# A change to a kernel

A Trainium2 kernel in raw Bass. Each change is traced through the code before it is run; then its result is given, and at the end why.

## The inputs

From the reference program:

~~~python
D_MODEL = 1024
BATCH = 1
SEQ = 128
DEPTH = 2
DEC_BATCH = 1
DEC_SEQ = 512
PAST_LEN = 128
GRID_W = 64
HEAD_DIM = 64
N_RET_HEADS = 8
N_NA_HEADS = 8
RET_WIDTH = N_RET_HEADS * HEAD_DIM
NA_WIDTH = N_NA_HEADS * HEAD_DIM
MIX_WIDTH = RET_WIDTH + NA_WIDTH
IN_WIDTH = 4 * RET_WIDTH + 3 * NA_WIDTH
D_FF = 2816
CONV_W = 3
CHUNK = 128
NA_KH_MAX = 8
NA_KW = 16
NA_QB = 16
NA_KB = 2 * NA_KW
ATTN_QBLOCK = 128
ROPE_BASE = 10000.0
EPS = 1e-6
NEG_INF = -1e9
kernel_name = "hymba_retention_natten_prefix_dit"
_drawn_inputs = setup_inputs
def setup_inputs(seed: int = 0) -> dict:
    key = jax.random.key(seed)
    ks = jax.random.split(key, 24)
    f32 = jnp.float32
    def nrm(k, shape, scale):
        return scale * jax.random.normal(k, shape, f32)
    decay_base = jnp.log(jnp.power(2.0, 5.0 + jnp.arange(N_RET_HEADS, dtype=f32)) - 1.0)
    return {
        'x_prompt': nrm(ks[0], (BATCH, SEQ, D_MODEL), 1.0),
        'x_sample': nrm(ks[1], (DEC_BATCH, DEC_SEQ, D_MODEL), 1.0),
        'c': nrm(ks[2], (DEC_BATCH, D_MODEL), 1.0),
        'cache_na_k': nrm(ks[3], (DEC_BATCH, DEPTH, PAST_LEN, N_NA_HEADS, HEAD_DIM), 1.0),
        'cache_na_v': nrm(ks[4], (DEC_BATCH, DEPTH, PAST_LEN, N_NA_HEADS, HEAD_DIM), 1.0),
        'state_ret_fwd': nrm(ks[5], (DEC_BATCH, DEPTH, N_RET_HEADS, HEAD_DIM, HEAD_DIM), 0.5),
        'state_ret_bwd': nrm(ks[6], (DEC_BATCH, DEPTH, N_RET_HEADS, HEAD_DIM, HEAD_DIM), 0.5),
        'c_ctx': nrm(ks[7], (D_MODEL,), 1.0),
        'ada_w': nrm(ks[8], (DEPTH, D_MODEL, 6 * D_MODEL), 0.5 * D_MODEL ** -0.5),
        'ada_b': nrm(ks[9], (DEPTH, 6 * D_MODEL), 0.02),
        'g_pre_mix': 1.0 + nrm(ks[10], (DEPTH, D_MODEL), 0.05),
        'g_post_mix': 1.0 + nrm(ks[11], (DEPTH, D_MODEL), 0.05),
        'g_pre_ffn': 1.0 + nrm(ks[12], (DEPTH, D_MODEL), 0.05),
        'g_post_ffn': 1.0 + nrm(ks[13], (DEPTH, D_MODEL), 0.05),
        'w_in': nrm(ks[14], (DEPTH, D_MODEL, IN_WIDTH), D_MODEL ** -0.5),
        'ret_decay_fwd': decay_base + nrm(ks[15], (DEPTH, N_RET_HEADS), 0.1),
        'ret_decay_bwd': decay_base + nrm(ks[16], (DEPTH, N_RET_HEADS), 0.1),
        'na_rpb': nrm(ks[17], (DEPTH, N_NA_HEADS, 2 * NA_KH_MAX - 1, 2 * NA_KW - 1), 0.5),
        'w_out': nrm(ks[18], (DEPTH, MIX_WIDTH, D_MODEL), MIX_WIDTH ** -0.5),
        'w_up': nrm(ks[19], (DEPTH, D_MODEL, 2 * D_FF), D_MODEL ** -0.5),
        'conv_w': nrm(ks[20], (DEPTH, CONV_W, 2 * D_FF), CONV_W ** -0.5),
        'conv_b': nrm(ks[21], (DEPTH, 2 * D_FF), 0.02),
        'w_down': nrm(ks[22], (DEPTH, D_FF, D_MODEL), D_FF ** -0.5),
    }
def setup_inputs(seed=0):
    import zlib
    import numpy as np
    out = dict(_drawn_inputs(seed))
    spreads = {}
    factors = {'state_ret_fwd': 8.0, 'state_ret_bwd': 8.0, 'conv_b': 5.187}
    for name, (base, spread) in spreads.items():
        noise = np.random.default_rng([zlib.crc32(name.encode()), seed]).standard_normal(out[name].shape)
        drawn = base * np.exp(spread * noise) if base else spread * noise
        out[name] = jnp.asarray(drawn.astype(out[name].dtype))
    for name, factor in factors.items():
        out[name] = (out[name] * factor).astype(out[name].dtype)
    return out
~~~

## The kernel

This version passes the check below. Parts that the changes do not touch are left out, as marked.

~~~python
from contextlib import ExitStack
import numpy as np
import concourse.bass as bass
from concourse import mybir
F32 = mybir.dt.float32
F32R = mybir.dt.float32r
ACT = mybir.ActivationFunctionType
ALU = mybir.AluOpType
AX = mybir.AxisListType
P = 128
D = 1024
DEPTH = 2
CTX = 128
LAT = 512
TOK = CTX + LAT
NT = TOK // P
TH = 2 * P
# ... lines 18 to 22 left out
HP = H // 2
F = 2816
KD = D // P
KF = F // P
W = 512
NB_IN = 7
W_IN_COL = [0, 1, 2, 3, 6, 5, 4]
B_TOK = 5
# ... lines 31 to 41 left out
ADA_FIRST = 2 * KD
# ... lines 43 to 82 left out
GROUPS = HP + 1
PAIRS = [(g, i) for g in range(GROUPS) for i in range(NQB)]
NPU = len(PAIRS)
# ... lines 86 to 107 left out
def build(nc, t):
    with ExitStack() as ctx:
# ... lines 110 to 117 left out
        ident = sb("ident", [P, P])
# ... lines 119 to 148 left out
        aT_hi = sb("aT_hi", [P, KD, TOK], F32R)
# ... lines 150 to 152 left out
        aT_lo = sb("aT_lo", [P, KD, TOK], F32R)
        with ExitStack() as s:
# ... lines 155 to 159 left out
            sg = sb("sg", [P, NT, W], F32, s)
# ... lines 161 to 191 left out
        bank = [ctx.enter_context(nc.psum_tensor(f"bank{i}", [P, 512], F32)) for i in range(8)]
# ... lines 193 to 232 left out
        kq_T = counted("kq_T", 2 * HP)
# ... lines 234 to 252 left out
        ret_done = counted("ret_done", NT)
        bias_done = counted("bias_done", HP)
        mix_tp = counted("mix_tp", NT + GROUPS)
        mix_hi = counted("mix_hi", NT + GROUPS)
        mix_lo = counted("mix_lo", NT + GROUPS)
        na_s = counted("na_s", 2 * NPU)
        na_m = counted("na_m", 2 * NPU)
        na_e = counted("na_e", 2 * NPU)
        na_t = counted("na_t", NPU)
        na_p = counted("na_p", NPU)
        na_av = counted("na_av", NPU)
# ... lines 264 to 284 left out
        na_v = nc.dram_tensor("na_v", [DEPTH, TOK, W], F32, kind="Internal").ap()
        block = ctx.enter_context(nc.Block())
        def at(s_, layer, n):
            return layer * PER[s_] + (n + PRIME[s_] + LEAD[s_])
# ... lines 289 to 299 left out
        def in_bank(b, tt):
            return (4, 5, 6, 7, 0)[tt] if b >= 3 else (NT * b + tt) % 7
# ... lines 302 to 309 stand in the diff
        RET_BANKS = (1, 2)
        RET_OUT = 3
# ... lines 312 to 318 left out
        def _(sp_):
# ... lines 320 to 330 left out
            for dst, src in [(ident[:], t["ident"]), (x[:, 0, :], t["xp"]),
                             (x[:, 1:3, :], t["xs"][0:2 * P, :].rearrange("(i p) d -> p i d", p=P))]:
                sp_.dma_start(dst, src).then_inc(x_in, 16)
# ... lines 334 to 338 left out
            for dst, src in [(rope[:], t["rope"]), (dist[:], t["dist"]), (qpos[:], t["qpos"]),
                             (kpos[:], t["kpos"]), (masks[:], t["masks"])]:
                sp_.dma_start(dst, src).then_inc(const_in, 16)
            for layer in range(DEPTH):
                lay = slice(layer, layer + 1)
                for dst, src in [(dec[:, 0, :], t["dec_f"][lay].to_broadcast([P, H])),
# ... lines 345 to 348 left out
                    sp_.dma_start(dst, src).then_inc(par_in, 16)
# ... lines 350 to 363 left out
                sp_.wait_ge(ret_done, at(ret_done, layer, NT))
                sp_.dma_start(vt[:, 0].rearrange("p h d -> p (h d)"), na_v[layer, 0:P]).then_inc(v_moved, 16)
                for g in range(NG):
                    p0, tile = (DH * ((g + 1) % 2), (g + 1) // 2) if 0 < g < NG - 1 else (DH * (g // (NG - 1)), NT - 1)
                    sp_.dma_start(vt[p0:p0 + DH, tile].rearrange("p h d -> p (h d)"),
                                  na_v[layer, P:TOK].rearrange("(r g c) n -> g r c n", g=NG, c=CG)[g]).then_inc(v_moved, 16)
                stream(layer, BIAS_ROUND + 3, BIAS_ROUND + 5)
                sp_.wait_ge(kq_T, at(kq_T, layer, HP))
                sp_.dma_start(t["nk"][lay].rearrange("o p (a q) -> (o p) a q", a=HP), kT[:, :, 0:P]).then_inc(kv_out, 16)
                stream(layer, BIAS_ROUND + 5, ROUNDS)
            for tt in range(NT):
                sp_.wait_ge(x_done, DEPTH * 2 * NT + NT + tt + 1)
                dst = t["yp"] if tt == 0 else t["ys"][(tt - 1) * P:tt * P, :]
                sp_.dma_start(dst, x[:, tt, :]).then_inc(y_out, 16)
# ... lines 378 to 382 left out
        def _(pool):
# ... lines 384 to 390 left out
            for layer in range(DEPTH):
# ... lines 392 to 396 left out
                for dst, tt in ((kdc[:], 0), (kdf[:, 0], 2), (kdf[:, 1], 3)):
                    decayed(dst, tt, 0).then_inc(kd_done, 1)
# ... lines 399 to 436 left out
        def toks(tt):
            return slice(tt * P, (tt + 1) * P)
# ... lines 439 to 446 left out
        def blk(ap):
            return ap.rearrange("p (a q) -> p a q", a=4)
# ... lines 449 to 455 left out
        def _(act):
# ... lines 457 to 461 left out
            def split_hi(g, layer):
                s, n = stream_of(g), width(g)
                act.wait_ge(*full(s, layer))
                act.wait_ge(w_used, at(w_used, layer, g - 3))
                act.activation(w_hi[:, g % 4, 0:n], raw[:, s % 4, 0:n], ACT.Copy).then_inc(hi_done, 1)
# ... lines 467 to 473 left out
            def scaled(w, tt, layer):
# ... lines 475 to 478 left out
                act.activation(xn[:, i % 2, :], x[:, tt, :], ACT.Copy, scale=rstd[:, tt:tt + 1]).then_inc(norm_x, 1)
# ... lines 480 to 491 left out
            def high(w, tt, layer):
# ... lines 493 to 495 left out
                act.activation(aT_hi[:, :, toks(tt)], tf[:, i % 2], ACT.Copy).then_inc(norm_hi, 1)
            def decay_factors(layer):
                act.wait_ge(lg_step, at(lg_step, layer, LG_ALL))
                act.wait_ge(par_in, at(par_in, layer, PER[par_in]))
                act.activation(sst[0:DH, 0], st0[0:DH], ACT.Copy)
                act.activation(sst[DH:P, NC - 1], st0[DH:P], ACT.Copy)
# ... lines 502 to 504 left out
            def decay_tables(layer):
                for a in range(HP):
                    for d in range(2):
                        i_ = act.activation(qexp[:, a, d, :], qpos[:, d, :], ACT.Exp, scale=lgp[:, d, a:a + 1])
# ... lines 509 to 519 stand in the diff
            def centred_squares(i, layer):
# ... lines 521 to 529 stand in the diff
                    act.wait_ge(kv_out, at(kv_out, layer, 32))
                    act.wait_ge(v_saved, at(v_saved, layer, 16))
                act.activation(dst[:, a, 0:P], lo[:, 0:P], ACT.Copy, scale=scale)
                for r0, r1, src in ((0, 2, lo[:, P:TH]), (2, ROWS, hi[:, 0:TOK - TH])):
                    if b == B_TOK:
                        out = dst[:, a, P:TOK].rearrange("p (g r c) -> p g r c", g=NG, c=CG)[:, :, r0:r1, :]
                        i_ = act.activation(out, key_order(src), ACT.Copy, scale=scale)
                    else:
                        out = dst[:, a, P:TOK].rearrange("p (j r c) -> p j r c", j=NQB, c=CB)[:, :, r0:r1, :]
                        i_ = act.activation(out, query_order(src), ACT.Copy, scale=scale)
                i_.then_inc(kq_T, 1)
# ... lines 541 to 564 left out
            def turn_ffn(layer):
                for tt in range(NT):
                    tile_squares(0, 1, tt, layer)
                    if tt == 4:
                        split_hi(W_UP0 + 1, layer)
# ... lines 570 to 573 left out
                    if tt == 3:
                        split_hi(W_UP0, layer)
                    row_squares(1, tt, layer)
                    scaled(1, tt, layer)
                split_hi(W_UP0 + 2, layer)
                high(1, NT - 2, layer)
                split_hi(W_UP0 + 3, layer)
                modulate(1, NT - 1, layer)
                high(1, NT - 1, layer)
            def turn_mix(layer):
                split_hi(0, layer + 1)
                split_hi(1, layer + 1)
                for tt in range(NT):
                    if tt == 2:
                        high(0, 0, layer + 1)
                        split_hi(2, layer + 1)
                    tile_squares(1, 1, tt, layer)
                    if tt == 2:
                        split_hi(3, layer + 1)
# ... lines 593 to 607 left out
            for tt in range(NT):
                modulate(0, tt, 0)
                high(0, tt, 0)
                if tt == 0:
                    for g in range(4):
                        split_hi(g, 0)
                if tt + 2 < NT:
                    scaled(0, tt + 2, 0)
            act.wait_ge(const_in, 16 * 5)
            for layer in range(DEPTH):
# ... lines 618 to 629 stand in the diff
                                    tt = (i + 1) % NT
                                    act.wait_ge(gn_step, at(gn_step, layer, i + 1))
                                    act.activation(gn[:, 3, tt, :], gn[:, 2, tt, :], ACT.Sqrt, bias=eps[:],
                                                   scale=1.0 / DH).then_inc(gn_std, 1)
# ... lines 634 to 639 stand in the diff
                            act.wait_ge(st_mm, at(st_mm, layer, 1))
                            act.activation(stt[:], bank[ST_BANK][:], ACT.Copy).then_inc(st_done, 1)
                    for tt in range(NT):
# ... lines 643 to 648 left out
                        if b == 3:
                            act.activation(sg[:, tt, :], src, ACT.Silu).then_inc(in_copied, 1)
                            continue
                        dst = vt[:, tt].rearrange("p h d -> p (h d)") if b == 2 else vn[:, tt, :]
                        act.activation(dst, src, ACT.Copy).then_inc(in_copied, 1)
                    split_hi(4 * (b + 1) + 3, layer)
                    if b == 1:
                        decay_factors(layer)
# ... lines 657 to 666 stand in the diff
                        n = width_of(PAIRS[i])
                        for e in range(2):
                            act.wait_ge(na_m, at(na_m, layer, 2 * i + e + 1))
                            src, scale = (bank[NA_S[i % 2][e]][:, 0:P], 1.0) if g == HP else (sp[:, i % 2, e, 0:n], -1.0)
                            act.activation(sp[:, i % 2, e, 0:n], src, ACT.Exp, bias=nmax[:, i % 2, e:e + 1], scale=scale,
                                           accum_out=esum[:, g % 2, 2 * jb + e:2 * jb + e + 1]).then_inc(na_e, 1)
                    if 1 <= i < NPU + 1:
                        u = i - 1
                        n = P * len(spans_of(PAIRS[u]))
                        act.wait_ge(na_t, at(na_t, layer, u + 1))
                        if u >= 2:
                            act.wait_ge(na_av, at(na_av, layer, u - 1))
                        for e in range(2):
                            e_ = act.activation(pt[:, u % 2, e, 0:n], bank[NA_T[e]][:, 0:n], ACT.Copy)
                        e_.then_inc(na_p, 1)
                    if i == 18:
                        act.wait_ge(mod_done, at(mod_done, layer, MOD_ALL - 1))
                        store_gates(0, layer)
                    if i >= 6 and i % 4 == 2:
                        g = (i - 6) // 4
                        act.wait_ge(mix_tp, at(mix_tp, layer, NT + g + 1))
                        src = bank[NA_O[g % 2]][:]
                        if g == HP:
                            act.activation(aT_hi[:, HP:KD, 0:P], blk(src), ACT.Copy).then_inc(mix_hi, 1)
                        else:
                            act.activation(query_order(aT_hi[:, HP + g, P:TOK]),
                                           src.rearrange("p (j r c) -> p j r c", j=NQB, c=CB), ACT.Copy).then_inc(mix_hi, 1)
                act.wait_ge(mix_lo, at(mix_lo, layer, NT + GROUPS))
                load_gates(0, gb_mix, layer)
                for g in range(W_OUT0 + 4, W_OUT0 + 7):
                    split_hi(g, layer)
                half_squares(0, 0, layer)
                split_hi(W_OUT0 + 7, layer)
# ... lines 700 to 703 left out
                with act.Fori(0, KF // 2) as j:
# ... lines 705 to 707 left out
                    for c in range(4):
# ... lines 709 to 711 left out
                        act.activation(cv[:, c, 0:TH], bank[c][:, 0:TH], ACT.Identity, bias=bias_, scale=tap(1, c, j, layer))
                        act.activation(cv[:, c, TH:TOK], bank[4 + c][:, 0:TOK - TH], ACT.Identity, bias=bias_,
                                       scale=tap(1, c, j, layer)).then_inc(tap_mid, 1)
                        act.wait_ge(raw_full[c], at(raw_full[c], layer, 16 * (j + (S_UP0 // 4 + 2))))
                        act.activation(w_hi[:, c, :], raw[:, c, :], ACT.Copy).then_inc(hi_done, 1)
# ... lines 717 to 719 left out
                for gi in range(G_DOWN):
                    if 2 <= gi and gi + 2 < G_DOWN:
                        split_hi(W_DOWN0 + gi + 2, layer)
# ... lines 723 to 725 left out
                    for kt in DOWN_KT[n][i]:
# ... lines 727 to 730 left out
                        act.activation(m_hi[:, kt % 4, :], m[:, kt, :], ACT.Copy).then_inc(mhi_done, 1)
# ... lines 732 to 736 left out
        def _(dve):
            def split_lo(g, layer):
                s, n = stream_of(g), width(g)
                dve.wait_ge(hi_done, at(hi_done, layer, g + 1))
                dve.tensor_tensor(w_lo[:, g % 4, 0:n], raw[:, s % 4, 0:n], w_hi[:, g % 4, 0:n].bitcast(F32),
                                  ALU.subtract).then_inc(raw_free[s % 4], 1)
# ... lines 743 to 747 left out
            def ada(col, layer):
                s = stream_ada(col)
                dve.wait_ge(*full(s, layer))
                n = col - ADA_FIRST if col >= ADA_FIRST else col + ADA - ADA_FIRST
                dve.wait_ge(ada_part, at(ada_part, layer, n))
                ada_products(col, raw[:, s % 4, :], s % 4, 0.0 if col < ADA_FIRST else
                             par[:, layer * NPAR + C_AB + col:layer * NPAR + C_AB + col + 1])
# ... lines 755 to 772 left out
            def low(w, tt, layer):
# ... lines 774 to 777 left out
                dve.tensor_tensor(aT_lo[:, :, toks(tt)], tf[:, i % 2], aT_hi[:, :, toks(tt)].bitcast(F32),
                                  ALU.subtract).then_inc(norm_lo, 1)
            def mod_pre(layer, bias_in_place):
                p = layer * NPAR
                if bias_in_place:
                    dve.wait_ge(ada_part, at(ada_part, layer - 1, ADA))
                    dve.wait_ge(*freed(stream_ada(ADA_FIRST - 1), layer - 1))
# ... lines 785 to 874 left out
            def chunk_state(s, layer):
# ... lines 876 to 879 left out
                parts = [(slice(0, DH), s - 1, s), (slice(DH, P), NC - s, NC - 1 - s)]
# ... lines 881 to 890 left out
            def weigh_scores(c, layer):
                for e in range(2):
# ... lines 893 to 897 left out
                    dve.tensor_tensor(pr[:, c % 2, e], blk(bank[RET_BANKS[e]][:]), dtab[:, e],
                                      ALU.mult).then_inc(ret_p, 1)
            def retention_block(layer):
                split_lo(16, layer)
                chunk_state(1, layer)
                split_lo(17, layer)
                decay_queries(0, layer)
                chunk_state(2, layer)
                split_lo(18, layer)
# ... lines 907 to 909 left out
                split_lo(19, layer)
                weigh_scores(1, layer)
            def retention(layer):
                for c in range(3):
                    split_lo(20 + c, layer)
# ... lines 915 to 918 left out
                    if c:
                        ada(ADA_FIRST + 5 + c, layer)
                split_lo(23, layer)
                centre(3, layer)
                for col in range(ADA_FIRST + 8, ADA_FIRST + 11):
                    ada(col, layer)
                centre(NC, layer)
                group_sums(layer)
                split_lo(24, layer)
            def centre(i, layer):
# ... lines 929 to 932 left out
                dve.wait_ge(gn_sum, at(gn_sum, layer, 2 * i + 1))
                dve.tensor_scalar(gn[:, 1, tt, :], gn[:, 0, tt, :], -1.0 / DH, None, ALU.mult).then_inc(gn_sum, 1)
# ... lines 935 to 940 stand in the diff
                    dve.wait_ge(gn_sq, at(gn_sq, layer, i + 1))
                    dve.tensor_reduce(gn[:, 2, tt, :], tm[:, tt, :].rearrange("p (h d) -> p h d", h=H), AX.X,
                                      ALU.add).then_inc(gn_step, 1)
            def group_norm(layer):
                for i in range(NT):
# ... lines 946 to 954 left out
                    dve.tensor_tensor(sg[:, tt, :], vt[:, tt].rearrange("p h d -> p (h d)"), sg[:, tt, :], ALU.mult).then_inc(ret_done, 1)
# ... lines 956 to 970 left out
            def turn_ffn(layer):
                for tt in range(NT):
                    post_tile(0, tt, layer)
                    if tt == 3:
                        split_lo(W_UP0, layer)
                    if tt >= 2:
                        low(1, tt - 2, layer)
                    if tt == 4:
                        split_lo(W_UP0 + 1, layer)
# ... lines 980 to 982 left out
                split_lo(W_UP0 + 2, layer)
                low(1, NT - 2, layer)
                split_lo(W_UP0 + 3, layer)
                modulate(1, NT - 1, layer)
                low(1, NT - 1, layer)
            def turn_mix(layer):
                mod_pre(layer + 1, True)
                split_lo(0, layer + 1)
                split_lo(1, layer + 1)
                for tt in range(NT):
                    if tt == 2:
                        low(0, 0, layer + 1)
                        split_lo(2, layer + 1)
# ... lines 996 to 1028 left out
            for tt in range(NT):
# ... lines 1030 to 1032 left out
                if tt == 0:
                    split_lo(0, 0)
                low(0, tt, 0)
                if tt == 0:
                    for g in range(1, 4):
                        split_lo(g, 0)
# ... lines 1039 to 1041 left out
            for layer in range(DEPTH):
# ... lines 1043 to 1048 left out
                split_lo(4, layer)
                split_lo(5, layer)
                rotate(0, (3, 4), layer)
                split_lo(6, layer)
                split_lo(7, layer)
                split_lo(8, layer)
                ada(ADA_FIRST, layer)
                ada(ADA_FIRST + 1, layer)
                split_lo(9, layer)
                decays(layer)
                split_lo(10, layer)
                rotate(1, range(NT), layer)
                split_lo(11, layer)
                for q in (0, 2):
                    split_lo(12 + q, layer)
                    split_lo(13 + q, layer)
                    ada(ADA_FIRST + q + 2, layer)
                    ada(ADA_FIRST + q + 3, layer)
                retention_block(layer)
                retention(layer)
                split_lo(25, layer)
                group_norm(layer)
                for g in range(26, 31):
                    if g in (26, 27, 29, 30):
                        col = ADA_FIRST + 11 + 2 * (g - 26 - g // 29)
# ... lines 1074 to 1085 stand in the diff
                        if g < HP and jb == 0:
                            dve.wait_ge(bias_done, at(bias_done, layer, g + 1))
                        dve.wait_ge(na_s, at(na_s, layer, 2 * i + 2))
                        if i >= 2:
                            dve.wait_ge(na_t, at(na_t, layer, i - 1))
                        for e in range(2):
                            src, n = bank[NA_S[i % 2][e]], width_of(PAIRS[i])
                            if g == HP:
                                dve.tensor_reduce(nmax[:, i % 2, e:e + 1], src[:, 0:P], AX.X, ALU.max,
                                                  negate=True).then_inc(na_m, 1)
                            else:
                                c0 = keys_of(jb)[0]
                                dve.tensor_tensor_reduce(sp[:, i % 2, e, 0:n], src[:, 0:n], bias[:, 2 * g + e, c0:c0 + n],
                                                         -1.0, BIG, ALU.add, ALU.min, nmax[:, i % 2, e:e + 1]).then_inc(na_m, 1)
                    if i in (3, 5, 7, 9, 11):
                        ada(ADA_FIRST + 19 + (i - 3) // 2, layer)
                    if i == 14:
                        dve.wait_ge(*freed(stream_ada(ADA_MIX - 1), layer))
                        times_gain(4 * KD, C_GF, 1.0, layer).then_inc(mod_done, 1)
                        times_gain(2 * KD, C_PM, 0.0, layer).then_inc(mod_done, 1)
                    if i >= 5 and i % 4 == 1:
# ... lines 1107 to 1111 left out
                        if g >= 2:
                            dve.wait_ge(mix_tp, at(mix_tp, layer, NT + g - 1))
# ... lines 1114 to 1116 left out
                    if i >= 6 and i % 4 == 2:
                        g = (i - 6) // 4
                        dve.wait_ge(mix_hi, at(mix_hi, layer, NT + g + 1))
                        src = bank[NA_O[g % 2]][:]
                        if g == HP:
                            dve.tensor_tensor(aT_lo[:, HP:KD, 0:P], blk(src), aT_hi[:, HP:KD, 0:P].bitcast(F32),
                                              ALU.subtract).then_inc(mix_lo, 1)
                        else:
                            dve.tensor_tensor(query_order(aT_lo[:, HP + g, P:TOK]),
                                              src.rearrange("p (j r c) -> p j r c", j=NQB, c=CB),
                                              query_order(aT_hi[:, HP + g, P:TOK].bitcast(F32)),
                                              ALU.subtract).then_inc(mix_lo, 1)
                for g, n in ((0, 3), (1, 3), (2, 2)):
                    split_lo(W_OUT0 + 4 + g, layer)
                    for col in range(ADA_MIX + 3 * g, ADA_MIX + 3 * g + n):
                        ada(col, layer)
# ... lines 1133 to 1135 left out
                split_lo(W_OUT0 + 7, layer)
                turn_ffn(layer)
                with dve.Fori(0, KF // 2) as j:
                    for c in range(4):
                        t_ = cv[:, c, :]
                        dve.wait_ge(tap_mid, at(tap_mid, layer, 4 * j + c + 1))
                        for lo, ps_, n in ((0, bank[c], CTX - 1), (CTX, bank[c], TH - CTX), (TH, bank[4 + c], TOK - TH - 1)):
                            dve.scalar_tensor_tensor(t_[:, lo + 1:lo + 1 + n], ps_[:, lo - (TH if lo >= TH else 0):lo - (TH if lo >= TH else 0) + n], tap(0, c, j, layer),
                                                     t_[:, lo + 1:lo + 1 + n], ALU.mult, ALU.add).then_inc(tap_left, 1)
                        dve.wait_ge(tap_left, at(tap_left, layer, 12 * j + 3 * c + 3))
                        for lo, ps_, n in ((1, bank[c], CTX - 1), (CTX + 1, bank[c], TH - CTX - 1), (TH, bank[4 + c], TOK - TH)):
                            i_ = dve.scalar_tensor_tensor(t_[:, lo - 1:lo - 1 + n], ps_[:, lo - (TH if lo >= TH else 0):lo - (TH if lo >= TH else 0) + n], tap(2, c, j, layer),
                                                          t_[:, lo - 1:lo - 1 + n], ALU.mult, ALU.add)
                        i_.then_inc(conv_done, 1)
                        dve.wait_ge(hi_done, at(hi_done, layer, 4 * j + (W_UP0 + 4 + c + 1)))
                        dve.tensor_tensor(w_lo[:, c, :], raw[:, c, :], w_hi[:, c, :].bitcast(F32),
                                          ALU.subtract).then_inc(raw_free[c], 1)
# ... lines 1153 to 1157 left out
                for gi in range(G_DOWN):
# ... lines 1159 to 1166 left out
                    for kt in DOWN_KT[n][i]:
# ... lines 1168 to 1171 left out
                        dve.tensor_tensor(m_lo[:, kt % 4, :], m[:, kt, :], m_hi[:, kt % 4, :].bitcast(F32),
                                          ALU.subtract).then_inc(mlo_done, 1)
# ... lines 1174 to 1179 left out
        def _(pe):
# ... lines 1181 to 1212 left out
            def first_block(tt, layer):
                pe.wait_ge(norm_lo, at(norm_lo, layer, tt + 1))
                for q in range(4):
                    if tt == 0:
                        pe.wait_ge(*freed(stream_of(q), layer))
                    for kk in range(2):
                        k = 2 * q + kk
                        i_ = mm3(bank[tt][:], aT_hi[:, k, toks(tt)], aT_lo[:, k, toks(tt)],
# ... lines 1221 to 1226 left out
            def qk_transposes(b, tts, layer):
                pe.wait_ge(rope_done, at(rope_done, layer, NT * b + max(tts[-1] + 1, 4)))
                for tt in tts:
                    n = NT * qk_blocks.index(b) + tt
# ... lines 1231 to 1233 left out
                    for a in range(HP):
                        i_ = pe.transpose(out[:, a * P:(a + 1) * P], tm[:, tt, a * P:(a + 1) * P], ident[:])
                    i_.then_inc(qk_tp, 1)
            def bank_free(b, tt, layer):
# ... lines 1238 to 1246 left out
                if tt < 2 and b - 2 in qk_blocks:
                    pe.wait_ge(qk_T, at(qk_T, layer, NT * qk_blocks.index(b - 2) + NT))
# ... lines 1249 to 1255 left out
            def kq_granule(b, a, layer):
                g, j = 4 * b + a, HP * (b - B_TOK) + a
# ... lines 1258 to 1260 left out
                    if j == 2:
                        pe.wait_ge(ret_p, at(ret_p, layer, 2 * NT))
# ... lines 1263 to 1270 stand in the diff
                        pe.matmul(out, wl, aT_hi[:, k, tok], start=k == 0, stop=False)
                    for out, tok in outs:
                        pe.matmul(out, wh, aT_lo[:, k, tok], start=False, stop=False)
                    for out, tok in outs:
                        i_ = pe.matmul(out, wh, aT_hi[:, k, tok], start=False, stop=k == KD - 1)
                i_.then_inc(w_used, 1)
            def in_granule(b, q, layer):
                g = 4 * b + q
                pe.wait_ge(*freed(stream_of(g), layer))
                for tt in range(NT):
                    if q == 0:
                        bank_free(b, tt, layer)
                    out, tok = bank[in_bank(b, tt)], slice(tt * P, (tt + 1) * P)
                    for kk in range(2):
                        k = 2 * q + kk
                        i_ = mm3(out[:], aT_hi[:, k, tok], aT_lo[:, k, tok],
# ... lines 1287 to 1292 left out
            def ret_scores(c, layer):
                tok = slice(P + P * c, 2 * P + P * c) if c < NC else slice(0, P)
# ... lines 1295 to 1298 left out
                for a in range(HP):
                    for e in range(2):
                        part = slice(DH * e, DH * (e + 1))
# ... lines 1302 to 1318 left out
            def ret_values(c, layer):
# ... lines 1320 to 1326 left out
                for h in range(H):
                    hs, a = halves[h]
                    part = slice(hs, hs + DH)
# ... lines 1330 to 1334 left out
            def ret_ctx_states(layer):
                pe.wait_ge(in_copied, at(in_copied, layer, NT))
                pe.wait_ge(kd_done, at(kd_done, layer, 4))
                for d in range(2):
                    for h in range(H):
                        kd = tm[:, 0, :].rearrange("p (h d) -> p h d", h=H) if d else kdc[:]
# ... lines 1341 to 1346 stand in the diff
                    pe.wait_ge(na_m, at(na_m, layer, 2 * u - 2))
                if u >= 2 and PAIRS[u - 2][0] == HP:
                    pe.wait_ge(na_e, at(na_e, layer, 2 * u - 2))
                outs = [bank[i] for i in NA_S[u % 2]]
                rows = [slice(DH * e, DH * (e + 1)) for e in range(2)]
                if g == HP:
                    for e in range(2):
                        pe.matmul(outs[e][:, 0:P], qT[rows[e], jb, 0:P], kT[rows[e], jb, 0:P],
                                  start=True, stop=True).then_inc(na_s, 1)
                    return
                _, n = keys_of(jb)
                g0 = max(2 * jb - 1, 0)
                c_loc, c_ctx = (0, n) if jb == 0 else (P, 0)
                q_ = [qT[rows[e], g, P + P * jb:2 * P + P * jb] for e in range(2)]
                for e in range(2):
                    pe.matmul(outs[e][:, c_ctx:c_ctx + P], q_[e], ctx_kT[rows[e], g, :], start=True, stop=True)
                for e in range(2):
                    pe.matmul(outs[e][:, c_loc:c_loc + n], q_[e], kT[rows[e], g, P + DH * g0:P + DH * g0 + n],
                              start=True, stop=True).then_inc(na_s, 1)
            def na_transposes(u, layer):
# ... lines 1367 to 1369 left out
                for e in range(2):
                    for i, (c0, p0, n, tile) in enumerate(spans_of(PAIRS[u])):
                        i_ = pe.transpose(bank[NA_T[e]][:, i * P:(i + 1) * P], sp[:, u % 2, e, c0 - p0:c0 - p0 + P], ident[:])
                i_.then_inc(na_t, 1)
            def na_values(u, layer):
                g, jb = PAIRS[u]
                pe.wait_ge(na_p, at(na_p, layer, u + 1))
                if jb == 0 and g >= 2:
                    pe.wait_ge(mix_lo, at(mix_lo, layer, NT + g - 1))
                spans = spans_of(PAIRS[u])
                for e in range(2):
                    h = 2 * (jb if g == HP else g) + e
                    out = bank[NA_O[g % 2]][:, (2 * jb + e) * DH:(2 * jb + e + 1) * DH]
                    for i, (c0, p0, n, tile) in enumerate(spans):
# ... lines 1384 to 1387 left out
            def na_outputs(g, layer):
                pe.wait_ge(na_n, at(na_n, layer, g + 1))
                for i in range(NQB):
                    i_ = pe.transpose(bank[NA_O[g % 2]][:, i * P:(i + 1) * P], nao[:, g % 2, i * P:(i + 1) * P], ident[:])
                i_.then_inc(mix_tp, 1)
            def second_half(tt, qs, layer):
                tok = toks(tt)
# ... lines 1395 to 1412 left out
            def up_product(c, halves_, k, last):
                wh, wl = w_hi[:, c, k * P:(k + 1) * P], w_lo[:, c, k * P:(k + 1) * P]
                outs = [(bank[c + 4 * i][:, 0:(TH, TOK - TH)[i]], slice(TH * i, (TH, TOK)[i])) for i in halves_]
                for out, tok in outs:
                    pe.matmul(out, wl, aT_hi[:, k, tok], start=k == 0, stop=False)
                for out, tok in outs:
                    pe.matmul(out, wh, aT_lo[:, k, tok], start=False, stop=False)
                for out, tok in outs:
                    i_ = pe.matmul(out, wh, aT_hi[:, k, tok], start=False, stop=k == KD - 1)
# ... lines 1422 to 1432 left out
            for layer in range(DEPTH):
                for b in range(1, B_TOK):
                    in_granule(b, 0, layer)
                    post = b - 1 in qk_blocks
# ... lines 1437 to 1466 left out
                for b in range(B_TOK, NB_IN):
                    for a in range(HP):
# ... lines 1469 to 1494 stand in the diff
                    if i >= 6 and i % 4 == 2:
                        na_outputs((i - 6) // 4, layer)
                for q in range(4):
                    g = W_OUT0 + q
                    pe.wait_ge(*freed(stream_of(g), layer))
                    if q == 2:
                        pe.wait_ge(mix_lo, at(mix_lo, layer, NT + GROUPS))
                    for tt in range(NT):
                        tok = slice(tt * P, (tt + 1) * P)
                        for kk in range(2):
                            k = 2 * q + kk
                            i_ = mm3(bank[tt][:], aT_hi[:, k, tok], aT_lo[:, k, tok],
# ... lines 1507 to 1537 left out
                for n in range(2):
# ... lines 1539 to 1545 left out
                    def down_tile(i, tt):
                        kts = DOWN_KT[n][i]
                        for kk, kt in enumerate(kts):
                            q = kt % 4
                            tok = slice(tt * P, (tt + 1) * P)
# ... lines 1551 to 1670 left out
~~~

## The check

Each version is built for the chip and then run in the instruction-level simulator with its race detector on. The run must end, and the outputs must be finite and agree with the reference within bounds. A version can fail by a data race, a semaphore race, a deadlock, NaN or inf, wrong values, a read of memory that it has not written, or a refusal by the build. The simulator fills memory that was never written with NaN and refuses most reads of bytes that still belong to an earlier tile.

## Change 1, to the kernel above

~~~diff
--- before.py
+++ after.py
@@ -302,8 +302,9 @@
         def qk_bank(b, tt):
             return in_bank(b, 3) if tt % 2 else 7
         qk_blocks = [0, 1]
-        MIX_BANKS = [4, 5, 6, 7, 4]
-        KQ_BANKS = [(4, 5), (6, 7), (0, 1), (2, 3)]
+        MIX_TILES = (1, 2, 3, 4, 0)
+        MIX_BANKS = [6, 7, 6, 7, 6]
+        KQ_BANKS = [(4, 5), (6, 7), (0, 1), (2, 3), (4, 5), (0, 1), (2, 3), (4, 5)]
         NA_S = [(0, 1), (2, 3)]
         NA_T = (4, 5)
         NA_O = (6, 7)
@@ -509,11 +510,11 @@
                 i_.then_inc(qexp_done, 1)
                 act.wait_ge(dt_lin, at(dt_lin, layer, 3))
                 act.activation(dtab[:], dtab[:], ACT.Exp).then_inc(dt_exp, 1)
-            def qk_evac(b, layer):
+            def qk_evac(b, tts, layer):
                 dst, scale = (kT, 1.0) if b else (qT, SCALE)
-                if layer:
+                if layer and tts[0] == 0:
                     act.wait_ge(kv_out, at(kv_out, layer - 1, 48))
-                for tt in range(NT):
+                for tt in tts:
                     act.wait_ge(qk_tp, at(qk_tp, layer, NT * qk_blocks.index(b) + tt + 1))
                     act.activation(dst[:, :, tt * P:(tt + 1) * P], blk(bank[qk_bank(b, tt)][:]), ACT.Copy,
                                    scale=scale).then_inc(qk_T, 1)
@@ -521,9 +522,13 @@
                 tt = (i + 1) % NT
                 act.wait_ge(gn_read, at(gn_read, layer, i + 1))
                 act.activation(tm[:, tt, :], vt[:, tt].rearrange("p h d -> p (h d)"), ACT.Square).then_inc(gn_sq, 1)
+            def mix_high(ns, layer):
+                for n in ns:
+                    act.wait_ge(mix_tp, at(mix_tp, layer, n + 1))
+                    act.activation(aT_hi[:, 0:HP, toks(MIX_TILES[n])], blk(bank[MIX_BANKS[n]][:]), ACT.Copy).then_inc(mix_hi, 1)
             def kq_evac(b, a, layer):
                 j = HP * (b - B_TOK) + a
-                lo, hi = (bank[i] for i in KQ_BANKS[j % 4])
+                lo, hi = (bank[i] for i in KQ_BANKS[j])
                 dst, scale = (kT, 1.0) if b == B_TOK else (qT, SCALE)
                 act.wait_ge(w_used, at(w_used, layer, 4 * b + a + 1))
                 if b == B_TOK and a == 0:
@@ -618,12 +623,12 @@
                 act.wait_ge(lg_step, at(lg_step, layer, LG_ABS))
                 act.activation(lgt[:, 2, :], lgt[:, 1, :], ACT.Exp, scale=-1.0).then_inc(lg_exp, 1)
                 for b in range(NB_IN):
-                    if b - 1 in qk_blocks:
-                        qk_evac(b - 1, layer)
                     if b >= B_TOK:
                         for q in range(4):
                             kq_evac(b, q, layer)
                             split_hi(4 * (b + 1) + q, layer)
+                            if b > B_TOK and q:
+                                mix_high((0, 1) if q == 1 else (2, 3) if q == 2 else (4,), layer)
                             if b == B_TOK and q == 0:
                                 centred_squares(NC, layer)
                                 for i in range(NT):
@@ -634,6 +639,8 @@
                         continue
                     for q in range(3):
                         split_hi(4 * (b + 1) + q, layer)
+                        if b - 1 in qk_blocks:
+                            qk_evac(b - 1, ((0, 1), (2, 3), (4,))[q], layer)
                         if b == 2 and q == 1:
                             decay_tables(layer)
                         if b == 3 and q == 0:
@@ -657,10 +664,6 @@
                     if b == 4:
                         for i in range(NC):
                             centred_squares(i, layer)
-                for tt in range(NT):
-                    act.wait_ge(mix_tp, at(mix_tp, layer, tt + 1))
-                    act.activation(aT_hi[:, 0:HP, tt * P:(tt + 1) * P], blk(bank[MIX_BANKS[tt]][:]),
-                                   ACT.Copy).then_inc(mix_hi, 1)
                 for i in range(NPU + 3):
                     if i < NPU:
                         g, jb = PAIRS[i]
@@ -935,6 +938,12 @@
                 dve.wait_ge(gn_sum, at(gn_sum, layer, 2 * i + 2))
                 dve.tensor_tensor(vt[:, tt], o, gn[:, 1, tt, :].unsqueeze(2).to_broadcast([P, H, DH]),
                                   ALU.add).then_inc(gn_read, 1)
+            def mix_low(ns, layer):
+                for n in ns:
+                    dve.wait_ge(mix_hi, at(mix_hi, layer, n + 1))
+                    dst = (slice(None), slice(0, HP), toks(MIX_TILES[n]))
+                    dve.tensor_tensor(aT_lo[dst], blk(bank[MIX_BANKS[n]][:]), aT_hi[dst].bitcast(F32),
+                                      ALU.subtract).then_inc(mix_lo, 1)
             def group_sums(layer):
                 for i in range(NT):
                     tt = (i + 1) % NT
@@ -1074,12 +1083,10 @@
                         ada(col, layer)
                         ada(col + 1, layer)
                     split_lo(g, layer)
+                    if g >= 29:
+                        mix_low((0, 1) if g == 29 else (2, 3), layer)
                 split_lo(31, layer)
-                for tt in range(NT):
-                    dve.wait_ge(mix_hi, at(mix_hi, layer, tt + 1))
-                    dst = (slice(None), slice(0, HP), slice(tt * P, (tt + 1) * P))
-                    dve.tensor_tensor(aT_lo[dst], blk(bank[MIX_BANKS[tt]][:]), aT_hi[dst].bitcast(F32),
-                                      ALU.subtract).then_inc(mix_lo, 1)
+                mix_low((4,), layer)
                 for i in range(NPU + 3):
                     if i < NPU:
                         g, jb = PAIRS[i]
@@ -1263,8 +1270,8 @@
                 elif j == 3:
                     pe.wait_ge(gn_read, at(gn_read, layer, NT))
                 else:
-                    pe.wait_ge(kq_T, at(kq_T, layer, j - 3))
-                outs = [(bank[KQ_BANKS[j % 4][i]][:, 0:n], slice(TH * i, TH * i + n)) for i, n in enumerate((TH, TOK - TH))]
+                    pe.wait_ge(kq_T, at(kq_T, layer, j - 3 if j == 4 else j - 2))
+                outs = [(bank[KQ_BANKS[j][i]][:, 0:n], slice(TH * i, TH * i + n)) for i, n in enumerate((TH, TOK - TH))]
                 for k in range(KD):
                     wh, wl = w_hi[:, g % 4, k * P:(k + 1) * P], w_lo[:, g % 4, k * P:(k + 1) * P]
                     for out, tok in outs:
@@ -1341,6 +1348,17 @@
                         i_ = pe.matmul(bank[ST_BANK][DH * d:DH * (d + 1), h * DH:(h + 1) * DH], kd[:, h, :],
                                        vt[:, 0, h, 0:DH], start=True, stop=True)
                 i_.then_inc(st_mm, 1)
+            def mix_transposes(ns, layer):
+                for n in ns:
+                    tt = MIX_TILES[n]
+                    pe.wait_ge(ret_done, at(ret_done, layer, n + 1))
+                    if n < 2:
+                        pe.wait_ge(kq_T, at(kq_T, layer, 2))
+                    else:
+                        pe.wait_ge(mix_lo, at(mix_lo, layer, n - 1))
+                    for a in range(HP):
+                        i_ = pe.transpose(bank[MIX_BANKS[n]][:, a * P:(a + 1) * P], sg[:, tt, a * P:(a + 1) * P], ident[:])
+                    i_.then_inc(mix_tp, 1)
             def na_scores(u, layer):
                 g, jb = PAIRS[u]
                 if u >= 2:
@@ -1469,26 +1487,19 @@
                         kq_granule(b, a, layer)
                         if b == B_TOK and a == 0:
                             ret_values(NC, layer)
-                for tt in range(NT):
-                    if tt == 0:
-                        pe.wait_ge(kq_T, at(kq_T, layer, 6))
-                    if tt == 4:
-                        pe.wait_ge(mix_lo, at(mix_lo, layer, 1))
-                    for a in range(HP):
-                        i_ = pe.transpose(bank[MIX_BANKS[tt]][:, a * P:(a + 1) * P], sg[:, tt, a * P:(a + 1) * P], ident[:])
-                    i_.then_inc(mix_tp, 1)
+                        if b > B_TOK and a:
+                            mix_transposes((0, 1) if a == 1 else (2, 3) if a == 2 else (4,), layer)
                 for i in range(NPU + 3):
                     if i < NPU:
-                        if i == 0:
-                            pe.wait_ge(kq_T, at(kq_T, layer, 7))
-                        if i == 1:
-                            pe.wait_ge(kq_T, at(kq_T, layer, 8))
+                        if i < 2:
+                            pe.wait_ge(kq_T, at(kq_T, layer, 6 + i))
                         na_scores(i, layer)
                     if i == 2:
                         pe.wait_ge(v_moved, at(v_moved, layer, PER[v_moved]))
+                        pe.wait_ge(mix_lo, at(mix_lo, layer, NT))
                     if 1 <= i < NPU + 1:
                         if i == 1:
-                            pe.wait_ge(mix_lo, at(mix_lo, layer, NT))
+                            pe.wait_ge(kq_T, at(kq_T, layer, 8))
                         na_transposes(i - 1, layer)
                     if 2 <= i < NPU + 2:
                         na_values(i - 2, layer)
~~~

### Trace

1. Hunks in order.
- Tables: adds `MIX_TILES`, moves the mix transposes to PSUM banks 6 and 7, and makes `KQ_BANKS` eight entries long.
- `qk_evac` takes a tile list, and its `kv_out` wait applies only when `tts[0] == 0`.
- New `mix_high` (ACT) reads the mix bank and writes `aT_hi[:, 0:HP, ...]`; `kq_evac` indexes `KQ_BANKS[j]`.
- ACT block loop: `qk_evac` moves behind `split_hi`, and `mix_high` enters the b = 6 loop at q = 1, 2, 3. The old mix loop goes.
- DVE: new `mix_low` is placed after `split_lo(29)`, `split_lo(30)` and `split_lo(31)`.
- PE: the `kq_T` wait becomes j-3 for j = 4 and j-2 after it. `mix_transposes` runs after granules a = 1, 2, 3 of b = 6. The waits before attention change.

2. KQ banks. j = 0..7 use (4,5), (6,7), (0,1), (2,3), (4,5), (0,1), (2,3), (4,5).
- j = 4 waits `kq_T` 1, the evacuation of j = 0 from (4,5).
- j = 5 waits 3, which covers j = 2 on (0,1).
- j = 6 waits 4, which covers j = 3 on (2,3).
- j = 7 waits 5, which covers j = 4 on (4,5).
ACT increments `kq_T` once per evacuation, in j order, so each count names the right tenant. The bank reuse holds.

3. Mix banks. n = 0 uses 6 and n = 1 uses 7. Both wait `pe.wait_ge(kq_T, at(kq_T, layer, 2))`, which follows j = 1, the only kq user of (6,7). n = 2, 3, 4 wait `mix_lo` 1, 2, 3, so `mix_low` has read bank 6 or 7 for n-2. `mix_low` itself waits `mix_hi` n+1, so ACT has also finished with the bank and the two engines do not collide there.

4. Source tile order. `MIX_TILES = (1, 2, 3, 4, 0)`, and `ret_done` is awaited at n+1. The loop body of `group_norm` is partly omitted, but the related loops use `tt = (i + 1) % NT`, the same 1, 2, 3, 4, 0. The line binding `tt` in `group_norm` itself is omitted. The printed write to `sg[:, tt, :]` carries the `ret_done` increment. Nothing contradicts the order.

5. Attention start.
- `na_scores(0)` uses banks 0, 1 after `kq_T` 6 (j = 5).
- `na_scores(1)` uses 2, 3 after 7 (j = 6).
- Transposes at i = 1 use 4, 5 after 8 (j = 7).
- Values at i = 2 use bank 6 after `mix_lo` NT.
The first scores read group 0 of qT, produced at j = 4, which `kq_T` 6 covers. Group 3 is read much later. These waits close.

6. Could the new order deadlock? In block 6:
- PE runs granules 24 and 25, then transposes n = 0, 1. These need `ret_done` 2, which DVE gives in `group_norm` after `split_lo(25)`.
- ACT at q = 1 runs `kq_evac(6,1)` and `split_hi(29)`, then `mix_high((0, 1))`, which needs `mix_tp` 2.
- DVE runs `split_lo(29)`, then `mix_low((0, 1))`.
- PE granule 26 needs the low part of 26, made before 29. Its transposes n = 2, 3 need `mix_lo` 1, 2.
- ACT q = 2 needs `w_used` 27 and then `mix_tp` 4. DVE reaches `mix_low((2, 3))` after `split_lo(30)`.
- The last trip has the same shape.
Each party waits on something earlier in the others' order, so no cycle appears.

7. `qk_evac` for b = 1, 2 now follows `split_hi(4 * (b + 1) + q, layer)`, which waits `w_used` 4b+q+1. Tile 4 is evacuated after granule 4b+2. Whether PE needs that evacuation sooner depends on the placement of `qk_transposes` in lines 1437-1466, which are left out. `bank_free` asks for these counts only in the next block, at q = 0. This point stays unsettled.

8. Who still reads `aT_hi` when `mix_high` writes it? The writer is `act.activation(aT_hi[:, 0:HP, toks(MIX_TILES[n])], ...)`. With q = 1 in b = 6 it runs after `mix_tp` 1 and 2, and the destinations are chunks 0..3 of tokens 128:256 and 256:384. The readers are in `kq_granule`: `pe.matmul(out, wl, aT_hi[:, k, tok], ...)` and `pe.matmul(out, wh, aT_hi[:, k, tok], ...)`, for k in range(8), with token slices 0:256 and 256:640. PE's order is granule 24, granule 25, transposes 0 and 1, granule 26, transposes 2 and 3, granule 27, transpose 4. So granules 26 and 27 come after the increments that release the ACT writes, and both read chunks 0..3 of exactly those tokens.

9. Does any wait hold ACT until granule 27 is done? `mix_high` waits only `mix_tp` n+1. Before it ACT has passed `w_used` 26 in `kq_evac(6, 1)` and in `split_hi(29)` (29-3 = 26), which means granule 25. Neither covers granule 26.
In the other direction, does PE wait for the ACT write? Granule 26 waits `kq_T` 4 and granule 27 waits `kq_T` 5. ACT reaches `kq_T` 6 before `mix_high`, so these counts precede the write; granule 27 also stands behind the `mix_lo` 1 and 2 waits of transposes 2 and 3, granule 26 does not. Lines 1258-1260 are omitted. Had they ordered granule 26 after the write, the granule would read retention output in place of the normalised input.
The removed loop sat after `for b in range(B_TOK, NB_IN)` on PE, so `mix_tp` 1 then implied granule 27 had finished. That implication is lost.

10. The low half has the same fault. `mix_low((0, 1))` writes `aT_lo[:, 0:4, 128:384]` after `mix_hi` 1 and 2, while granule 26 reads `aT_lo[:, k, tok]`; PE granule 26 is not awaited by it, except through `split_lo(29)`, whose `hi_done` 30 implies only `w_used` 26. The second pair of tiles, at q = 2, is released after granule 26 and still meets granule 27. Only n = 4 follows the last granule.

11. Could the buffers be different ones? `aT_hi` and `aT_lo` are each allocated once, as `[P, KD, TOK]`, and both accesses use that name. With H = 8, HP = 4, so chunks 0..3 are half of the contraction. The overlap is real.

12. Weighing. Bank reuse, bank hand-over and the attention waits close. The certain fault is the ACT write of `aT_hi` for tiles 1 and 2 against the PE reads of granule 26, with no ordering in either direction in the printed lines. It exists in layer 0 whatever the schedule, and the same holds for `aT_lo`. Wrong q heads (chunks a = 2, 3) would follow, but the race detector should meet the unordered pair first. The forecast is a data race in SBUF on `aT_hi`.

Verdict before the run: it fails with a data race (chance of passing: 3 in 100).

### Result

The version failed with a data race.

~~~text
RaceCondition: Single-core race (core 0)
WRITE(aT_hi) without proper synchronization with prior op READ(aT_hi) which is PE instruction #1221, but this WRITE is only synchronized with PE instructions through #1212.
Prior Instruction I-6205 :  PE Matmult out=[dt.float32@bank2_set:[[512, 128], [1, 256]]] in=[dt.float32r@aT_hi_set:[[5120, 128], [1, 256]], dt.float32r@w_hi_set+2048:[[4096, 128], [1, 128]]] start_tensor_calc=False stop_tensor_calc=False tile_size=(128, 128) tile_position=(0, 0) 
Current Instruction I-928 : ACT Activation wait:S[mix_tp]>=1 out=[dt.float32r@aT_hi_set+128:[[5120, 128], [640, 4], [1, 128]]] in=[dt.float32@bank6_set:[[512, 128], [1, 512]], 0, 1, 0] func=ActivationFunctionType.Copy  update:S[mix_hi]++1
~~~

## Trying a fix

Steps 8 to 10 found this: n = 0's `aT_hi` write, released by `mix_tp>=1`, meets granule 26's #1221 (bank2, `w_hi` slot 2). `mix_high` must await `w_used` 28, which also orders `mix_low`; transposes 2 and 3 must then follow granule 27, or their `mix_lo` waits deadlock.

~~~diff
--- before.py
+++ after.py
@@ -524,4 +524,5 @@
                 act.activation(tm[:, tt, :], vt[:, tt].rearrange("p h d -> p (h d)"), ACT.Square).then_inc(gn_sq, 1)
             def mix_high(ns, layer):
+                act.wait_ge(w_used, at(w_used, layer, 4 * NB_IN))
                 for n in ns:
                     act.wait_ge(mix_tp, at(mix_tp, layer, n + 1))
@@ -1488,6 +1489,6 @@
                         if b == B_TOK and a == 0:
                             ret_values(NC, layer)
-                        if b > B_TOK and a:
-                            mix_transposes((0, 1) if a == 1 else (2, 3) if a == 2 else (4,), layer)
+                        if b > B_TOK and a in (1, 3):
+                            mix_transposes((0, 1) if a == 1 else (2, 3, 4), layer)
                 for i in range(NPU + 3):
                     if i < NPU:
~~~

`w_used` 28 is granule 27's increment, so both halves are written after their last block 6 reader; DVE inherits the order through `mix_hi`. Granules 26 and 27 need `kq_T` 4 and 5 and splits up to 27, all ahead of the blocked points, so no cycle appears. Tiles 0 and 1 still transpose early. The risks are the left-out `group_norm` and `qk_transposes` lines, and layer 1, which the first race may have hidden. Chance of passing: 85 in 100.

The patched version passed the check.

The run confirms that the patch cures the fault; no chip ran it. It gives up evacuating mix tiles beside granules 26 and 27, and transposing n = 2, 3 between them. "`mix_high` must await `w_used` 28" is too strong: all transposes after granule 27 would also serve. "Tiles 0 and 1 still transpose early" is wrong: n = 0, 1 are tiles 1 and 2. No run tested a hunk alone. The waits by which granules 26 and 27 await their splits are not printed (lines 1258-1260 are left out), so for them the absence of a cycle rests on the run that passed.

## Why change 1 failed

A write must be ordered after another engine's earlier reads of its bytes, as the message and the code show. The Trainium skill's architecture overview says engines run in parallel and unsynchronised access is a real hazard, so a chip could compute q from overwritten activations. Before the change, the transpose loop stood after all kq granules, so the count that released the write also covered them.

The trace in hindsight. The forecast was right, and steps 8 and 9 decided it. The first result confirms the `aT_hi` pair. The `aT_lo` hazard of step 10 was never reported, because that run stopped first; the patched version orders it as well, through `mix_hi`. Step 4 rested on the omitted `tt` line of `group_norm`, and step 7 on the omitted `qk_transposes` placement. The patched version keeps the values of `MIX_TILES` and the `qk_evac` order, and it passed, so the check found no fault in either.

To carry over. When a write moves ahead of reads on another engine that still need the old bytes, list every such reader and check that some wait, or a chain of waits, orders the write after each of them.
